# A change to a kernel

A Trainium2 kernel in Tile. Each change is traced through the code before it is run; then its result is given, and at the end why.

## The inputs

From the reference program:

~~~python
D_MODEL = 1024
BATCH = 1
SEQ = 256
DEPTH = 2
N_MIXERS = 2
N_HEADS = 8
HEAD_DIM = D_MODEL // N_HEADS
DIFF_HALF = HEAD_DIM // 2
MOBA_BLOCK = 256
MOBA_TOPK = 3
Q_BLOCK = 128
D_FF = -(-8 * D_MODEL // (3 * 256)) * 256
N_BUCKETS = 32
MAX_EXACT = N_BUCKETS // 2
MAX_DISTANCE = 2048
N_MOBA_LAYERS = (DEPTH + 1) // 2
N_DIFF_LAYERS = DEPTH // 2
RMS_EPS = 1e-6
NEG_INF = -1e30
DEPTH_2 = 1
N_MIXERS_2 = 3
CONF_CONV_WIDTH = 31
POOL_WINDOWS = (2, 4, 8, 16)
POOL_GROUPS = len(POOL_WINDOWS)
POOL_GROUP_DIM = D_MODEL // POOL_GROUPS
SHORT_CONV_WIDTH = 3
FFN_CONV_WIDTH = 3
D_FF_2 = 2816
LN_EPS = 1e-5
N_A = (DEPTH_2 + N_MIXERS_2 - 1) // N_MIXERS_2
N_B = (DEPTH_2 + N_MIXERS_2 - 2) // N_MIXERS_2
N_C = (DEPTH_2 + N_MIXERS_2 - 3) // N_MIXERS_2
_drawn_inputs = setup_inputs
def setup_inputs(seed=0):
    out = dict(first_inputs(seed))
    for name, value in second_inputs(seed + 1).items():
        if name != "x":
            out[name + "_2"] = value
    return out
def setup_inputs(seed=0):
    import zlib
    import numpy as np
    out = dict(_drawn_inputs(seed))
    spreads = {}
    factors = {'mod_b_2': 2.814,
     'norm_pre_mix_2': 5.671,
     'norm_post_mix_2': 6.04,
     'norm_pre_ffn_2': 4.676,
     'norm_post_ffn_2': 6.213,
     'a_pw1_b_2': 8.0,
     'a_dw_b_2': 7.641,
     'a_ln_g_2': 5.156,
     'a_ln_b_2': 8.0,
     'a_pw2_b_2': 8.0,
     'f_dw_b_2': 8.0}
    for name, (base, spread) in spreads.items():
        noise = np.random.default_rng([zlib.crc32(name.encode()), seed]).standard_normal(out[name].shape)
        drawn = base * np.exp(spread * noise) if base else spread * noise
        out[name] = __import__('jax').numpy.asarray(drawn.astype(out[name].dtype))
    for name, factor in factors.items():
        out[name] = (out[name] * factor).astype(out[name].dtype)
    return out
~~~

## The kernel

This version passes the check below.

~~~python
import math
from contextlib import ExitStack
import numpy as np
import concourse.bass as bass
import concourse.tile as tile
from concourse import mybir
from concourse.masks import make_identity
from concourse._compat import with_exitstack
F32 = mybir.dt.float32
F32R = mybir.dt.float32r
AF = mybir.ActivationFunctionType
ALU = mybir.AluOpType
PSUM = bass.MemoryType.PSUM
DRAM = bass.MemoryType.DRAM
P = 128
S = 256
D = 1024
NH = 8
DH = 128
FF = 2816
NK = D // P
EPS = 1e-6
LN_EPS = 1e-5
CW = 31
N_BUCKETS = 32
MAX_DISTANCE = 2048
BIG = 1e30
DVE_TILES = 2
PE_TILES = tuple(range(DVE_TILES, D // P))
UW = S + CW
def bucket_rows():
    exact = N_BUCKETS // 2
    rel = np.maximum(255 - np.arange(384), 0)
    nf = np.maximum(rel, 1).astype(np.float32)
    large = exact + (np.log(nf / np.float32(exact)) / np.float32(math.log(MAX_DISTANCE / exact))
                     * np.float32(N_BUCKETS - exact)).astype(np.int32)
    large = np.minimum(large, N_BUCKETS - 1)
    b = np.where(rel < exact, rel, large)
    return (b[None, :] == np.arange(N_BUCKETS)[:, None]).astype(np.float32)
@with_exitstack
def net(ctx: ExitStack, tc: tile.TileContext, a, out):
    nc = tc.nc
    def pool(name, bufs, **kw):
        return ctx.enter_context(tc.tile_pool(name=name, bufs=bufs, **kw))
    one = pool("one", 1)
    rawp = pool("rawp", 4)
    hlp = pool("hlp", 8)
    coef = pool("coef", 3)
    two = pool("two", 2)
    work = pool("work", 10)
    small = pool("small", 4)
    big = pool("big", 1)
    acc = pool("acc", 4, space=PSUM)
    up = pool("up", 2, space=PSUM)
    tr = pool("tr", 2, space=PSUM)
    dram = pool("dram", 1, space=DRAM)
    spare = ["v", "oh", "ol"]
    def load(parts):
        if spare:
            raw = big.tile([P, 2048], F32, name="raw0", tag=spare.pop())
        else:
            raw = rawp.tile([P, 2048], F32, name="raw")
        for dst, src in parts(raw):
            nc.sync.dma_start(dst, src)
        return raw
    def parked(*tags):
        rooms = []
        for tag in tags:
            if tag == "q":
                for _ in range(2):
                    t = two.tile([P, 1024], F32R, name="park", tag=tag)
                    rooms.append(t)
            else:
                t = big.tile([P, 2, 1024], F32R, name="park", tag=tag)
                rooms += [t[:, 0, :], t[:, 1, :]]
        return rooms
    def split(raw, blocks=False, rooms=None):
        pieces = []
        for j in range(2):
            r = raw[:, 1024 * j:1024 * j + 1024]
            if rooms:
                h, l = rooms[2 * j], rooms[2 * j + 1]
            else:
                h = hlp.tile([P, 1024], F32R, name="h")
                l = hlp.tile([P, 1024], F32R, name="l")
            if blocks:
                r = raw.rearrange("p (k n) -> p k n", k=8)[:, :, j * P:j * P + P]
                h, l = (t.rearrange("p (k n) -> p k n", k=8) for t in (h, l))
            nc.scalar.activation(h, r, AF.Copy)
            for k in (slice(0, 4), slice(4, 8)) if blocks else (slice(0, 512), slice(512, 1024)):
                nc.vector.tensor_sub(l[:, k], r[:, k], h[:, k].bitcast(F32))
            pieces.append((h, l))
        return pieces
    def rows_unit(w, k0, c0, rooms=None):
        return split(load(lambda raw: [(
            raw.rearrange("p (k n) -> p k n", k=2),
            w[k0 * P:k0 * P + 256, c0:c0 + 1024].rearrange("(k p) n -> p k n", p=P))]), rooms=rooms)
    def cols_unit(w, cols):
        width = 256 // len(cols)
        def parts(raw):
            v = raw.rearrange("p (k n) -> p k n", k=8)
            return [(v[:, :, i * width:i * width + width],
                     w[:, c:c + width].rearrange("(k p) n -> p k n", p=P))
                    for i, c in enumerate(cols)]
        return split(load(parts), blocks=True)
    def half_unit(w, q, cols, rooms=None):
        def parts(raw):
            v = raw.rearrange("p (k n) -> p k n", k=4)
            return [(v[:, :, i * 256:i * 256 + 256],
                     w[512 * q:512 * q + 512, c:c + 256].rearrange("(k p) n -> p k n", p=P))
                    for i, c in enumerate(cols)]
        return [tuple(t.rearrange("p (k n) -> p k n", k=2) for t in hl) for hl in split(load(parts), rooms=rooms)]
    def mm3(ps, lh, ll, rh, rl, start, stop):
        nc.tensor.matmul(ps, lh, rh, start=start, stop=False, skip_group_check=True)
        nc.tensor.matmul(ps, lh, rl, start=False, stop=False, skip_group_check=True)
        nc.tensor.matmul(ps, ll, rh, start=False, stop=stop, skip_group_check=True)
    ident = one.tile([P, P], F32, name="ident")
    make_identity(nc, ident)
    ones32 = one.tile([P, 32], F32, name="ones32")
    nc.vector.memset(ones32, 1.0)
    mhalf = one.tile([P, 1], F32, name="mhalf")
    nc.gpsimd.memset(mhalf, -0.5)
    x = one.tile([P, 2, D], F32, name="x")
    def silu_vec(src, name):
        c = one.tile([P, 8], F32, name=name + "_v")
        nc.sync.dma_start(c, src.rearrange("(p k) -> p k", p=P))
        cs = one.tile([P, 8], F32, name=name + "_s")
        nc.scalar.activation(cs, c, AF.Silu)
        return cs
    c1 = silu_vec(a["c"][0], "c1")
    c2 = silu_vec(a["c_2"][0], "c2")
    def halves(t):
        return [t[:, 0:512], t[:, 512:1024]]
    def bcast(vec):
        return bass.AP(tensor=vec.tensor, offset=vec.offset, ap=[[0, P], [1, D]])
    def bcast_coef(vec):
        t = coef.tile([P, D], F32, name="coef")
        nc.sync.dma_start(t, bcast(vec))
        return t
    scratch = dram.tile([18, D], F32, name="scratch")
    bquad = one.tile([P, 256], F32, name="bquad")
    gquad = one.tile([P, 256], F32, name="gquad")
    for t in (bquad, gquad):
        nc.gpsimd.memset(t, 0.0)
    def load_quad(vec, t):
        nc.sync.dma_start(t.rearrange("(g r) n -> g r n", r=32)[:, 0, :], vec.rearrange("(g n) -> g n", g=4))
        return t
    def mod_load(w, j, r):
        return load(lambda raw: [(
            raw.rearrange("p (k n) -> p k n", k=2),
            w[:, j * D:j * D + D].rearrange("(p k) n -> p k n", k=8)[:, 2 * r:2 * r + 2, :])])
    def mod_sum(w, j, c, init=None):
        t = None
        for r in range(4):
            raw = mod_load(w, j, r)
            for kk in range(2):
                k = 2 * r + kk
                src = raw[:, 1024 * kk:1024 * kk + 1024]
                if k == 0:
                    t = one.tile([P, D], F32, name="gemv")
                if k == 0 and init is None:
                    nc.vector.tensor_scalar(t, src, c[:, 0:1], None, op0=ALU.mult)
                else:
                    nc.vector.scalar_tensor_tensor(t, src, c[:, k:k + 1], t if k else init, op0=ALU.mult, op1=ALU.add)
            yield t if r == 3 else None
    def mod_finish(ps, b, j, g, slot):
        bq = load_quad(b[j * D:j * D + D], bquad)
        row = work.tile([P, 256], F32, name="row", tag="w")
        nc.vector.tensor_add(row, ps, bq)
        if g is not None:
            gq = load_quad(g, gquad)
            if j % 3 == 1:
                nc.vector.scalar_tensor_tensor(row, row, 1.0, gq, op0=ALU.add, op1=ALU.mult)
            else:
                nc.vector.tensor_mul(row, row, gq)
        nc.sync.dma_start(scratch[slot].rearrange("(g n) -> g n", g=4),
                          row.rearrange("(g r) n -> g r n", r=32)[:, 0, :])
    jobs = []
    for layer in range(3):
        if layer < 2:
            w, b, c = a["ada_w"][layer], a["ada_b"][layer], c1
            gains = [a["norm_g"][layer, i] for i in range(4)]
        else:
            w, b, c = a["mod_w_2"][0], a["mod_b_2"][0], c2
            gains = [a[n][0] for n in ("norm_pre_mix_2", "norm_post_mix_2", "norm_pre_ffn_2", "norm_post_ffn_2")]
        g_of = {0: None, 1: gains[0], 2: gains[1], 3: None, 4: gains[2], 5: gains[3]}
        for j in (1, 0, 2, 4, 3, 5):
            jobs.append((w, b, j, g_of[j], layer * 6 + j, c))
    done = set()
    def background():
        for w, b, j, g, slot, c in jobs[2:]:
            for t in mod_sum(w, j, c):
                if t is not None:
                    ps = tr.tile([P, 512], F32, name="tr")
                    for q in range(4):
                        nc.tensor.matmul(ps[32 * q:32 * q + 32, 0:256], ones32, t[:, 256 * q:256 * q + 256],
                                         start=True, stop=True, tile_position=(0, 32 * q), skip_group_check=True)
                    mod_finish(ps[:, 0:256], b, j, g, slot)
                    done.add(slot)
                yield
    bg = background()
    plan = {"left": 0, "slots": 0}
    def bg_plan(steps, slots):
        plan.update(left=steps, slots=slots)
    def bg_step():
        if plan["slots"] <= 0:
            return
        n = -(-plan["left"] // plan["slots"])
        plan["slots"] -= 1
        plan["left"] -= n
        for _ in range(n):
            next(bg, None)
    def fetch(layer, j):
        slot = layer * 6 + j
        while slot not in done:
            next(bg)
        return bcast_coef(scratch[slot])
    def first_coefs():
        ones = one.tile([1, P], F32, name="ones")
        nc.vector.memset(ones, 1.0)
        banks = [[acc.tile([P, 512], F32, name="acc") for _ in range(2)] for _ in range(2)]
        gains = [up.tile([P, 512], F32, name="up") for _ in range(2)]
        rows = [two.tile([1, D], F32, name="brow", tag="q") for _ in range(2)]
        grow = two.tile([1, D], F32, name="grow", tag="kk")
        def spread(ps, row, stop):
            for n in range(2):
                nc.tensor.matmul(ps[n], ones, row[:, 512 * n:512 * n + 512], start=True, stop=stop)
        def products(i):
            w, b, j, g, slot, c = jobs[i]
            for r in range(4):
                raw = mod_load(w, j, r)
                if i == r == 0:
                    for m in range(2):
                        nc.sync.dma_start(rows[m], b[None, jobs[m][2] * D:jobs[m][2] * D + D])
                    nc.sync.dma_start(grow, g[None, :])
                if r == 0:
                    spread(banks[i], rows[i], False)
                if i == 0 and r == 3:
                    for h in range(2):
                        nc.sync.dma_start(x[:, h, :], a["x"][0, h * P:h * P + P, :])
                for kk in range(2):
                    k = 2 * r + kk
                    for n in range(2):
                        c0 = 1024 * kk + 512 * n
                        nc.tensor.matmul(banks[i][n], c[:, k:k + 1].to_broadcast([P, P]), raw[:, c0:c0 + 512],
                                         start=False, stop=k == 7)
        products(0)
        spread(gains, grow, True)
        gain = coef.tile([P, D], F32, name="coef")
        A = coef.tile([P, D], F32, name="coef")
        for n in range(2):
            sl = slice(512 * n, 512 * n + 512)
            nc.scalar.activation(gain[:, sl], gains[n], AF.Copy)
            nc.vector.scalar_tensor_tensor(A[:, sl], banks[0][n], 1.0, gain[:, sl], op0=ALU.add, op1=ALU.mult)
        products(1)
        return halves(A), banks[1]
    nb = big.tile([P, NH, S], F32, name="nb")
    def bias_tiles():
        tab = two.tile([N_BUCKETS, NH], F32, name="tab", tag="kk")
        nc.sync.dma_start(tab, a["rel_bias"])
        hot = two.tile([N_BUCKETS, 384], F32, name="hot", tag="kk")
        nc.sync.dma_start(hot, a["hot"])
        ps = tr.tile([P, 512], F32, name="tr")
        nc.tensor.matmul(ps[:NH, 0:384], tab, hot, start=True, stop=True)
        u = two.tile([NH, 384], F32, name="urow", tag="kk")
        nc.vector.tensor_scalar(u, ps[:NH, 0:384], -1.0, None, op0=ALU.mult)
        nc.vector.memset(u[:, 256:384], BIG)
        d = dram.tile([NH, 384], F32, name="biasrows")
        nc.sync.dma_start(d, u)
        flip = work.tile([P, P], F32, name="flip", tag="w")
        nc.sync.dma_start(flip, a["flip"])
        for i in range(NH // 2):
            t = two.tile([P, 2, S], F32, name="toep", tag="kk")
            nc.sync.dma_start(t, bass.AP(tensor=d.tensor, offset=d.offset + 768 * i, ap=[[1, P], [384, 2], [1, S]]))
            ps = tr.tile([P, 512], F32, name="tr")
            nc.tensor.matmul(ps, flip, t.rearrange("p h n -> p (h n)"), start=True, stop=True)
            nc.scalar.activation(nb[:, 2 * i:2 * i + 2, :].rearrange("p h n -> p (h n)"), ps, AF.Copy)
    lam_init = 0.8 - 0.6 * math.exp(-0.3 * 1)
    nlam = one.tile([P, 1], F32, name="nlam")
    def lam_col():
        v = a["diff_lambda"][0]
        t = two.tile([P, 4, 64], F32, name="lamv", tag="kk")
        nc.sync.dma_start(t, bass.AP(tensor=v.tensor, offset=v.offset, ap=[[0, P], [64, 4], [1, 64]]))
        e = small.tile([P, 2], F32, name="lame")
        j = two.tile([P, 64], F32, name="lamj", tag="kk")
        for i in range(2):
            nc.vector.scalar_tensor_tensor(j, t[:, 2 * i, :], 1.0, t[:, 2 * i + 1, :], op0=ALU.mult, op1=ALU.mult,
                                           accum_out=e[:, i:i + 1])
        ex = small.tile([P, 2], F32, name="lamx")
        nc.scalar.activation(ex, e, AF.Exp)
        df = small.tile([P, 1], F32, name="lamd")
        nc.vector.tensor_sub(df, ex[:, 1:2], ex[:, 0:1])
        nc.vector.tensor_scalar(nlam, df, -lam_init, None, op0=ALU.add)
    vcol = one.tile([P, 41], F32, name="vcol")
    fcol = one.tile([P, 4, 44], F32, name="fcol")
    dcol = one.tile([P, DVE_TILES, CW], F32, name="dcol")
    def columns():
        r1 = two.tile([41, P], F32, name="rowsa", tag="kk")
        at = 0
        for v, n in ((a["a_pw1_b_2"][0], 16), (a["a_dw_b_2"][0], 8), (a["a_ln_g_2"][0], 8),
                     (a["a_ln_b_2"][0], 8), (a["diff_subln_g"][0], 1)):
            nc.sync.dma_start(r1[at:at + n, :], v.rearrange("(k p) -> k p", p=P))
            at += n
        ps = tr.tile([P, 512], F32, name="tr")
        nc.tensor.transpose(ps[:, :41], r1, ident[:41, :41])
        nc.vector.tensor_copy(vcol, ps[:, :41])
        nc.vector.tensor_scalar(vcol[:, 40:41], vcol[:, 40:41], 1.0 - lam_init, None, op0=ALU.mult)
        for i in range(4):
            rf = two.tile([44, P], F32, name="rowsf", tag="kk")
            v = a["f_dw_b_2"][0] if i == 3 else a["f_dw_w_2"][0, i]
            nc.sync.dma_start(rf, v.rearrange("(k p) -> k p", p=P))
            ps = tr.tile([P, 512], F32, name="tr")
            nc.tensor.transpose(ps[:, :44], rf, ident[:44, :44])
            nc.vector.tensor_copy(fcol[:, i, :], ps[:, :44])
        rd = two.tile([CW, DVE_TILES * P], F32, name="rowsd", tag="kk")
        nc.sync.dma_start(rd, a["a_dw_w_2"][0, :, 0:DVE_TILES * P])
        ps = tr.tile([P, 512], F32, name="tr")
        for t in range(DVE_TILES):
            nc.tensor.transpose(ps[:, t * CW:t * CW + CW], rd[:, t * P:t * P + P], ident[:CW, :CW])
        nc.vector.tensor_copy(dcol.rearrange("p t k -> p (t k)"), ps[:, :DVE_TILES * CW])
    sel = one.tile([P, 32], F32, name="sel")
    taps = one.tile([P, 8, 32], F32, name="taps")
    conv_lhs = {}
    def conv_taps():
        w = a["a_dw_w_2"][0]
        for j in range(4):
            rows = slice(32 * j, 32 * j + 32)
            nc.vector.tensor_copy(sel[rows, :], ident[rows, rows])
        for i in range(2):
            r = work.tile([P, 4, 32], F32, name="tapr", tag="w")
            if i == 1:
                nc.vector.memset(r[96:128, 3, :], 0.0)
            for q in range(4):
                m = 4 * i + q
                n = min(4, CW - 4 * m)
                nc.sync.dma_start(r[32 * q:32 * q + 32, 0:n, :],
                                  bass.AP(tensor=w.tensor, offset=w.offset + 4 * m * D, ap=[[32, 32], [D, n], [1, 32]]))
            ps = tr.tile([P, 512], F32, name="tr")
            nc.tensor.transpose(ps[:, 0:P], r.rearrange("p j c -> p (j c)"), ident)
            nc.vector.tensor_copy(taps[:, 4 * i:4 * i + 4, :].rearrange("p m t -> p (m t)"), ps[:, 0:P])
    def conv_weights(ts):
        for t in ts:
            i = PE_TILES.index(t)
            if i < 4:
                if i % 2 == 0:
                    base = big.tile([P, 2, 8, 4, 32], F32, name="dwl", tag=("oh", "ol")[i // 2])
                d = base[:, i % 2]
            elif i == 4:
                d = one.tile([P, 8, 4, 32], F32, name="dwl4", tag="gemv")
            else:
                d = coef.tile([P, 8, 4, 32], F32, name="dwl5", tag="coef")
            for m in range(8):
                nc.vector.tensor_tensor(d[:, m], taps[:, m, 4 * t:4 * t + 4].unsqueeze(2).to_broadcast([P, 4, 32]),
                                        sel[:, None, :].to_broadcast([P, 4, 32]), op=ALU.mult)
            conv_lhs[t] = d
    b_pw1, b_dw, ln_g, ln_b, subg = (vcol[:, i:j] for i, j in ((0, 16), (16, 24), (24, 32), (32, 40), (40, 41)))
    def squares(ss, i, src):
        junk = one.tile([P, 512], mybir.dt.bfloat16, name="junk")
        nc.scalar.activation(junk, src, AF.Square, scale=1.0 / 32, accum_out=ss[:, i:i + 1])
    def rstd_of(ss):
        v = small.tile([P, 1], F32, name="var")
        nc.gpsimd.tensor_scalar(v, ss[:, 0:1], ss[:, 1:2], EPS, op0=ALU.add, op1=ALU.add)
        r = small.tile([P, 1], F32, name="rstd")
        nc.gpsimd.tensor_tensor(r, v, mhalf, op=ALU.pow)
        return r
    def scaled(src, by):
        ss = small.tile([P, 2], F32, name="ss")
        ts = []
        for n in range(2):
            squares(ss, n, src[n])
            t = two.tile([P, 512], F32, name="hn")
            nc.vector.tensor_mul(t, src[n], by[n])
            ts.append(t)
        return ts, rstd_of(ss)
    def residual(h, ys, gate):
        ts, r = scaled(ys, halves(gate))
        for n in range(2):
            sl = slice(512 * n, 512 * n + 512)
            nc.vector.scalar_tensor_tensor(x[:, h, sl], ts[n], r, x[:, h, sl], op0=ALU.mult, op1=ALU.add)
    def new_T(name):
        th = big.tile([P, NK, S], F32R, name=name + "h")
        tl = big.tile([P, NK, S], F32R, name=name + "l")
        return th, tl
    def norm_T(h, scale, shift, T):
        ts, r = scaled(halves(x[:, h, :]), scale)
        for n, t in enumerate(ts):
            nc.vector.scalar_tensor_tensor(t, t, r, shift[n], op0=ALU.mult, op1=ALU.add)
        for n, t in enumerate(ts):
            ps = tr.tile([P, 512], F32, name="tr")
            for q in range(4):
                nc.tensor.transpose(ps[:, q * P:q * P + P], t[:, q * P:q * P + P], ident)
            v = ps.rearrange("p (k n) -> p k n", k=4)
            dst = [u[:, 4 * n:4 * n + 4, h * P:h * P + P] for u in T]
            nc.scalar.activation(dst[0], v, AF.Copy)
            nc.vector.tensor_sub(dst[1], v, dst[0].bitcast(F32))
    def tok(T, k, h):
        return [t[:, k, h * P:h * P + P] for t in T]
    def rows_matmul(ps, T, unit, k0, h, nk, ns=(0, 1)):
        last = k0 + 2 == nk
        order = [(i, n) for n in ns for i in range(2)] if last else [(i, n) for i in range(2) for n in ns]
        for i, n in order:
            lh, ll = tok(T, k0 + i, h)
            wh, wl = unit[i]
            sl = slice(512 * n, 512 * n + 512)
            mm3(ps[n], lh, ll, wh[:, sl], wl[:, sl], k0 + i == 0, k0 + i == nk - 1)
    def project(T, w, c0, tags=(), between=None, early=0):
        ps = [[acc.tile([P, 512], F32, name="acc") for _ in range(2)] for _ in range(2)]
        units = []
        for u in range(4):
            units.append(rows_unit(w, 2 * u, c0, parked(*tags) if u == 0 else None))
            bg_step()
            if u == 3:
                for e in range(early):
                    rows_matmul(ps[1], T, units[e], 2 * e, 1, NK)
                    between(3 + e)
            rows_matmul(ps[0], T, units[u], 2 * u, 0, NK)
            if between and u < 3:
                between(u)
        yield 0, ps[0]
        for n in range(2):
            for u in range(early, 4):
                rows_matmul(ps[1], T, units[u], 2 * u, 1, NK, (n,))
        yield 1, ps[1]
    def cols_matmul(ps, T, unit, between=None):
        for b, (wh, wl) in enumerate(unit):
            for k in range(NK):
                mm3(ps[:, b, :], wh[:, k, :], wl[:, k, :], T[0][:, k, :], T[1][:, k, :], k == 0, k == NK - 1)
            if between:
                between()
    def lead(T, w, cols, count):
        units, tiles = [], []
        def half(j, h):
            ps = up.tile([P, 512], F32, name="up")
            for i, (wh, wl) in enumerate(units[j]):
                for kk in range(2):
                    k = 2 * i + kk
                    lh, ll = tok(T, k, h)
                    mm3(ps, lh, ll, wh[:, kk, :], wl[:, kk, :], k == 0, k == NK - 1)
            nc.scalar.activation(tiles[j][:, h, :], ps, AF.Copy)
        for j in range(count):
            units.append([pc for q in range(2) for pc in half_unit(
                w, q, [c + 256 * j for c in cols], parked("v", "nb") if j == q == 0 else None)])
            t = two.tile([P, 2, 512], F32, name="led", tag="q")
            tiles.append(t)
            half(j, 0)
        for j in range(count):
            half(j, 1)
            for b in range(2):
                ps = tr.tile([P, 512], F32, name="tr")
                for i in range(2):
                    for h in range(2):
                        c0 = 256 * i + 128 * b
                        nc.tensor.transpose(ps[:, 256 * i + 128 * h:256 * i + 128 * h + 128],
                                            tiles[j][:, h, c0:c0 + 128], ident)
                yield ps.rearrange("p (b n) -> p b n", b=2)
    def col_blocks(T, w, cols, n, count=2):
        yield from lead(T, w, cols, count)
        for t in range(2 * count, n):
            ps = up.tile([P, 512], F32, name="up")
            pv = ps.rearrange("p (b n) -> p b n", b=2)
            cols_matmul(pv, T, cols_unit(w, [c + t * P for c in cols]))
            yield pv
    def block(diff, h, blk, q, kk, v, T):
        nk = P * (blk + 1)
        qs = slice(blk * P, blk * P + P)
        vs = slice(h * DH, h * DH + DH)
        nc2 = 2 if diff else 1
        ps = up.tile([P, 512], F32, name="up")
        mn = small.tile([P, 2], F32, name="mn")
        sm = small.tile([P, 2], F32, name="sm")
        e = []
        for c in range(nc2):
            sc = slice(c * nk, c * nk + nk)
            nc.tensor.matmul(ps[:, sc], q[:, c, qs] if diff else q[:, qs], kk[:, 0:nk], start=True, stop=True)
        for c in range(nc2):
            sc = slice(c * nk, c * nk + nk)
            s = work.tile([P, nk], F32, name="sc", tag="w")
            nc.vector.tensor_tensor_reduce(out=s, in0=ps[:, sc], in1=nb[:, h, S - nk:], scale=1.0, scalar=3.0e38,
                                           op0=ALU.add, op1=ALU.min, accum_out=mn[:, c:c + 1])
            nc.scalar.activation(s, s, AF.Exp, bias=mn[:, c:c + 1], scale=-1.0, accum_out=sm[:, c:c + 1])
            e.append(s)
        r = small.tile([P, 2], F32, name="rs")
        nc.vector.reciprocal(r[:, 0:nc2], sm[:, 0:nc2])
        if diff:
            rl = small.tile([P, 1], F32, name="rl")
            nc.vector.tensor_mul(rl, r[:, 1:2], nlam)
            nc.vector.tensor_scalar(e[1], e[1], rl, None, op0=ALU.mult)
            nc.vector.scalar_tensor_tensor(e[0], e[0], r[:, 0:1], e[1], op0=ALU.mult, op1=ALU.add)
        else:
            nc.vector.tensor_scalar(e[0], e[0], r[:, 0:1], None, op0=ALU.mult)
        yield
        pt = tr.tile([P, 512], F32, name="tr")
        for i in range(blk + 1):
            nc.tensor.transpose(pt[:, i * P:i * P + P], e[0][:, i * P:i * P + P], ident)
        et = work.tile([P, nk], F32, name="et", tag="w")
        nc.scalar.activation(et, pt[:, 0:nk], AF.Copy)
        po = up.tile([P, 512], F32, name="up")
        for i in range(blk + 1):
            lr = (v[:, i, vs], et[:, i * P:i * P + P])
            nc.tensor.matmul(po[:, 0:P], *(lr[::-1] if diff else lr), start=i == 0, stop=i == blk)
        if not diff:
            nc.scalar.activation(T[0][:, h, qs], po[:, 0:P], AF.Copy)
            nc.vector.tensor_sub(T[1][:, h, qs], po[:, 0:P], T[0][:, h, qs].bitcast(F32))
            return
        ss = small.tile([P, 1], F32, name="oss")
        junk = one.tile([P, 512], mybir.dt.bfloat16, name="junk")
        nc.scalar.activation(junk[:, 0:128], po[:, 0:P], AF.Square, accum_out=ss)
        var = small.tile([P, 1], F32, name="ovar")
        nc.gpsimd.tensor_scalar(var, ss, 1.0 / DH, EPS, op0=ALU.mult, op1=ALU.add)
        r = small.tile([P, 1], F32, name="orstd")
        nc.gpsimd.tensor_tensor(r, var, mhalf, op=ALU.pow)
        o = work.tile([P, P], F32, name="on", tag="w")
        nc.vector.tensor_scalar(o, po[:, 0:P], r, None, op0=ALU.mult)
        yield
        pn = tr.tile([P, 512], F32, name="tr")
        nc.tensor.transpose(pn[:, 0:P], o, ident)
        nc.scalar.activation(T[0][:, h, qs], pn[:, 0:P], AF.Identity, scale=subg)
        nc.vector.scalar_tensor_tensor(T[1][:, h, qs], pn[:, 0:P], subg, T[0][:, h, qs].bitcast(F32),
                                       op0=ALU.mult, op1=ALU.subtract)
    def attention(diff, T, w_qkv, w_o, first):
        v = big.tile([P, 2, D], F32, name="v")
        for h, ps in project(T, w_qkv, 2 * D, ("oh", "ol")):
            for n in range(2):
                nc.scalar.activation(v[:, h, 512 * n:512 * n + 512], ps[n], AF.Copy)
        O = new_T("o")
        pairs = []
        flight, waiting = [], []
        def advance(new=None):
            if new is not None:
                flight.append(new)
            for g in flight[::-1] if new is None else [new] + flight[-2::-1]:
                if next(g, flight) is flight:
                    flight.remove(g)
        def heads(i):
            q, kk = pairs[i]
            for blk in range(2):
                for hh in range(2):
                    waiting.append(lambda hh=hh, blk=blk: block(diff, 2 * i + hh, blk, q[:, hh], kk[:, hh], v, O))
        def step():
            if waiting:
                advance(waiting.pop(0)())
            elif flight:
                advance()
        for i in range(4):
            pq = acc.tile([P, 512], F32, name="acc")
            cols_matmul(pq.rearrange("p (b n) -> p b n", b=2), T, cols_unit(w_qkv, [256 * i]), step)
            bg_step()
            pv = pq.rearrange("p (b n) -> p b n", b=2)
            if diff:
                q = two.tile([P, 2, 2, S], F32, name="q")
                nc.gpsimd.memset(q[64:128, :, 0, :], 0.0)
                nc.gpsimd.memset(q[0:64, :, 1, :], 0.0)
                for cc in range(2):
                    rows = slice(64 * cc, 64 * cc + 64)
                    nc.scalar.activation(q[rows, :, cc, :], pv[rows], AF.Copy, scale=-64.0 ** -0.5)
            else:
                q = two.tile([P, 2, S], F32, name="q")
                nc.scalar.activation(q, pv, AF.Copy, scale=-float(DH) ** -0.5)
            pk = acc.tile([P, 512], F32, name="acc")
            cols_matmul(pk.rearrange("p (b n) -> p b n", b=2), T, cols_unit(w_qkv, [D + 256 * i]), step)
            bg_step()
            kk = two.tile([P, 2, S], F32, name="kk")
            nc.scalar.activation(kk, pk.rearrange("p (b n) -> p b n", b=2), AF.Copy)
            pairs.append((q, kk))
            heads(i)
        step()
        def between(u):
            step()
            while u == 3 and (waiting or flight):
                step()
        yield from project(O, w_o, 0, (), between, 1)
    def swiglu(T, w_in, w_out, hooks):
        NCH = FF // 256
        LAG = 2
        ups, hid, downs = {}, {}, {}
        banks = [[acc.tile([P, 512], F32, name="acc") for _ in range(2)] for _ in range(2)]
        def up_load(j):
            ups[j] = [pc for q in range(2) for pc in half_unit(w_in, q, [256 * j, FF + 256 * j],
                                                               parked("v", "q") if j == q == 0 else None)]
        def up_half(j, h):
            ps = up.tile([P, 512], F32, name="up")
            for i, (wh, wl) in enumerate(ups[j]):
                for kk in range(2):
                    k = 2 * i + kk
                    lh, ll = tok(T, k, h)
                    mm3(ps, lh, ll, wh[:, kk, :], wl[:, kk, :], k == 0, k == NK - 1)
            g = work.tile([P, 256], F32, name="sg", tag="w")
            nc.scalar.activation(g, ps[:, 0:256], AF.Silu)
            m = work.tile([P, 256], F32, name="m", tag="w")
            nc.vector.tensor_mul(m, g, ps[:, 256:512])
            hid[j, h] = m
        def turn(j, h):
            m = hid.pop((j, h))
            ps = tr.tile([P, 512], F32, name="tr")
            for i in range(2):
                nc.tensor.transpose(ps[:, i * P:i * P + P], m[:, i * P:i * P + P], ident)
            mh = work.tile([P, 2, P], F32R, name="mh", tag="w")
            ml = work.tile([P, 2, P], F32R, name="ml", tag="w")
            v = ps[:, 0:256].rearrange("p (b n) -> p b n", b=2)
            nc.scalar.activation(mh, v, AF.Copy)
            nc.vector.tensor_sub(ml, v, mh.bitcast(F32))
            hid[j, h] = (mh, ml)
        def down_half(j, h, ns=(0, 1)):
            mh, ml = hid[j, h]
            for n in ns:
                sl = slice(512 * n, 512 * n + 512)
                for b, (wh, wl) in enumerate(downs[j]):
                    mm3(banks[h][n], mh[:, b, :], ml[:, b, :], wh[:, sl], wl[:, sl],
                        j == 0 and b == 0, j == NCH - 1 and b == 1)
        for j in range(LAG):
            up_load(j)
            up_half(j, 0)
        for j in range(LAG):
            up_half(j, 1)
            turn(j, 0)
            turn(j, 1)
        late = []
        for j in range(LAG, NCH + LAG):
            if j < NCH:
                up_load(j)
                up_half(j, 0)
                up_half(j, 1)
                bg_step()
                if j in hooks:
                    hooks[j]()
            d = j - LAG
            downs[d] = rows_unit(w_out, 2 * d, 0)
            down_half(d, 0)
            if d < NCH - 3:
                down_half(d, 1)
            else:
                late.append(d)
            if j < NCH:
                turn(j, 0)
                turn(j, 1)
            bg_step()
        yield 0, banks[0]
        for n in range(2):
            for d in late:
                down_half(d, 1, (n,))
        yield 1, banks[1]
    def conformer(T, w1, w2, b2):
        lw = conv_lhs
        ud = dram.tile([D, UW], F32, name="ud")
        us = {}
        z = None
        for t, pv in enumerate(col_blocks(T, w1, [0, D], NK)):
            if t == 0:
                z = big.tile([P, NK, S], F32, name="z", tag="nb")
            if t == 4:
                conv_weights(PE_TILES[4:])
            sg = work.tile([P, S], F32, name="sg", tag="w")
            nc.scalar.activation(sg, pv[:, 1, :], AF.Sigmoid, bias=b_pw1[:, 8 + t:9 + t])
            if t in PE_TILES:
                u = two.tile([P, UW], F32, name="up", tag="kk")
            else:
                if not us:
                    ub = big.tile([P, DVE_TILES, UW], F32, name="ud", tag="v")
                u = us[t] = ub[:, t, :]
            nc.gpsimd.memset(u[:, 0:CW - 1], 0.0)
            nc.gpsimd.memset(u[:, S + CW - 1:], 0.0)
            nc.vector.scalar_tensor_tensor(u[:, CW - 1:S + CW - 1], pv[:, 0, :], b_pw1[:, t:t + 1], sg,
                                           op0=ALU.add, op1=ALU.mult)
            if t in PE_TILES:
                nc.sync.dma_start(ud[t * P:t * P + P, :], u)
        def conv_dve(ts):
            for t in ts:
                nc.scalar.activation(z[:, t, :], us[t][:, 0:S], AF.Identity, scale=dcol[:, t, 0:1],
                                     bias=b_dw[:, t:t + 1])
            for i in range(1, CW):
                for t in ts:
                    nc.vector.scalar_tensor_tensor(z[:, t, :], us[t][:, i:i + S], dcol[:, t, i:i + 1], z[:, t, :],
                                                   op0=ALU.mult, op1=ALU.add)
        ends = {}
        def conv_pe(t, h):
            ur = hlp.tile([P, 4, P + 28], F32, name="ur", tag="hl"[t % 2])
            for j in range(4):
                src = ud[t * P:t * P + P, h * P + j:]
                nc.sync.dma_start(ur[32 * j:32 * j + 32], bass.AP(tensor=ud.tensor, offset=src.offset,
                                                                ap=[[UW, 32], [32 * UW, 4], [1, P + 28]]))
            ps = acc.tile([P, 512], F32, name="acc")
            for m in range(8):
                for g in range(4):
                    mm = nc.tensor.matmul(ps[32 * g:32 * g + 32, 0:P], lw[t][:, m, g, :], ur[:, g, 4 * m:4 * m + P],
                                          start=m == 0, stop=m == 7, tile_position=(0, 32 * g), skip_group_check=True)
            ends[t, h] = mm.ins
            nc.scalar.activation(z[:, t, h * P:h * P + P], ps[:, 0:P], AF.Identity, bias=b_dw[:, t:t + 1])
        G = new_T("t")
        def ln_stats(h):
            hs = slice(h * P, h * P + P)
            pss = []
            st = small.tile([P, 2, 6], F32, name="bst")
            for n in range(2):
                ps = tr.tile([P, 512], F32, name="tr")
                for q in range(4):
                    with tc.issue_after(ends[max(PE_TILES[0], min(PE_TILES[-1], 4 * n + q + 2)), h]):
                        nc.tensor.transpose(ps[:, q * P:q * P + P], z[:, 4 * n + q, hs], ident)
                nc.vector.bn_stats(st[:, n, :], ps)
                pss.append(ps)
            mv = small.tile([P, 2], F32, name="bmv")
            nc.vector.bn_aggr(mv, st)
            var = small.tile([P, 1], F32, name="var")
            nc.gpsimd.tensor_scalar(var, mv[:, 1:2], LN_EPS, None, op0=ALU.add)
            r = small.tile([P, 1], F32, name="rstd")
            nc.gpsimd.tensor_tensor(r, var, mhalf, op=ALU.pow)
            ts = []
            for n in range(2):
                t = two.tile([P, 512], F32, name="hn")
                nc.vector.tensor_scalar(t, pss[n], mv[:, 0:1], r, op0=ALU.subtract, op1=ALU.mult)
                ts.append(t)
            return ts
        def ln_apply(h, ts):
            hs = slice(h * P, h * P + P)
            for n, t in enumerate(ts):
                ps = up.tile([P, 512], F32, name="up")
                sv = two.tile([P, 4, P], F32, name="sv", tag="kk")
                for q in range(4):
                    nc.tensor.transpose(ps[:, q * P:q * P + P], t[:, q * P:q * P + P], ident)
                for q in range(4):
                    k = 4 * n + q
                    nc.scalar.activation(sv[:, q, :], ps[:, q * P:q * P + P], AF.Silu, scale=ln_g[:, k:k + 1],
                                         bias=ln_b[:, k:k + 1])
                dst = [g[:, 4 * n:4 * n + 4, hs] for g in G]
                nc.scalar.activation(dst[0], sv, AF.Copy)
                nc.vector.tensor_sub(dst[1], sv, dst[0].bitcast(F32))
        conv_dve(range(DVE_TILES))
        for t in PE_TILES:
            conv_pe(t, 0)
        ts = ln_stats(0)
        for t in PE_TILES[:3]:
            conv_pe(t, 1)
        ln_apply(0, ts)
        for t in PE_TILES[3:]:
            conv_pe(t, 1)
        ts = ln_stats(1)
        def between(u):
            if u == 1:
                ln_apply(1, ts)
        bb = two.tile([P, D], F32, name="bb", tag="q")
        nc.sync.dma_start(bb, bcast(b2))
        for h, ps in project(G, w2, 0, (), between):
            ys = []
            for n in range(2):
                y = two.tile([P, 512], F32, name="y", tag="kk")
                nc.vector.tensor_add(y, ps[n], bb[:, 512 * n:512 * n + 512])
                ys.append(y)
            yield h, ys
    def conv_ffn(T, w_up, w_down):
        NT = FF // P
        banks = [[acc.tile([P, 512], F32, name="acc") for _ in range(2)] for _ in range(2)]
        hid, downs = {}, {}
        blocks = col_blocks(T, w_up, [0, FF], NT)
        def up_tile(t):
            pv = next(blocks)
            zz = two.tile([P, 2, S], F32, name="zz", tag="q")
            for b in range(2):
                f = b * 22 + t
                nc.scalar.activation(zz[:, b, :], pv[:, b, :], AF.Identity, scale=fcol[:, 2, f:f + 1],
                                     bias=fcol[:, 3, f:f + 1])
                for i in range(2):
                    lag = 2 - i
                    nc.vector.scalar_tensor_tensor(zz[:, b, lag:], pv[:, b, 0:S - lag], fcol[:, i, f:f + 1],
                                                   zz[:, b, lag:], op0=ALU.mult, op1=ALU.add)
            g = work.tile([P, 256], F32, name="sg", tag="w")
            nc.scalar.activation(g, zz[:, 0, :], AF.Silu)
            m = work.tile([P, 256], F32, name="m", tag="w")
            nc.vector.tensor_mul(m, g, zz[:, 1, :])
            mh = work.tile([P, S], F32R, name="mh", tag="w")
            ml = work.tile([P, S], F32R, name="ml", tag="w")
            nc.scalar.activation(mh, m, AF.Copy)
            nc.vector.tensor_sub(ml, m, mh.bitcast(F32))
            hid[t] = (mh, ml)
        def down_half(t, h, ns=(0, 1)):
            mh, ml = (m[:, h * P:h * P + P] for m in hid[t])
            wh, wl = downs[t // 2][t % 2]
            for n in ns:
                sl = slice(512 * n, 512 * n + 512)
                mm3(banks[h][n], mh, ml, wh[:, sl], wl[:, sl], t == 0, t == NT - 1)
        late = []
        LAG = 2
        for t in range(NT + LAG):
            if t < NT:
                up_tile(t)
                bg_step()
            d = t - LAG
            if d >= 0:
                if d % 2 == 0:
                    downs[d // 2] = rows_unit(w_down, d, 0)
                down_half(d, 0)
                if d < NT - 4:
                    down_half(d, 1)
                else:
                    late.append(d)
        yield 0, banks[0]
        for n in range(2):
            for d in late:
                down_half(d, 1, (n,))
        yield 1, banks[1]
    first = first_coefs()
    T = new_T("t")
    for h in range(2):
        norm_T(h, first[0], first[1], T)
    bias_tiles()
    lam_col()
    hooks = ({4: columns, 6: conv_taps}, {5: lambda: conv_weights(PE_TILES[0:2]), 7: lambda: conv_weights(PE_TILES[2:4])})
    stages = []
    for layer in range(2):
        w_qkv, w_o = ((a["moba_w_qkv"][0], a["moba_w_o"][0]), (a["diff_w_qkv"][0], a["diff_w_o"][0]))[layer]
        stages.append((layer, 2, lambda T, l=layer, q=w_qkv, o=w_o: attention(l == 1, T, q, o, l == 0)))
        stages.append((layer, 5, lambda T, l=layer: swiglu(T, a["ffn_w_in"][l], a["ffn_w_out"][l], hooks[l])))
    stages.append((2, 2, lambda T: conformer(T, a["a_pw1_w_2"][0], a["a_pw2_w_2"][0], a["a_pw2_b_2"][0])))
    stages.append((2, 5, lambda T: conv_ffn(T, a["f_up_w_2"][0], a["f_down_w_2"][0])))
    plans = ((12, 12), (20, 20), (4, 12), (24, 20), (0, 0), (4, 8))
    for i, (layer, gate, run) in enumerate(stages):
        bg_plan(*plans[i])
        for h, ys in run(T):
            if h == 0:
                g = fetch(layer, gate)
                if i + 1 < len(stages):
                    l2, j2 = (layer, 3) if gate == 2 else (layer + 1, 0)
                    scale, shift = halves(fetch(l2, j2 + 1)), halves(fetch(l2, j2))
                    T = new_T("o" if i == 4 else "t")
            residual(h, ys, g)
            if i + 1 < len(stages):
                norm_T(h, scale, shift, T)
            else:
                for n in range(2):
                    sl = slice(512 * n, 512 * n + 512)
                    nc.sync.dma_start(out[0, h * P:h * P + P, sl], x[:, h, sl])
_INS = ["x", "c", "rel_bias", "ada_w", "ada_b", "norm_g", "moba_w_qkv", "moba_w_o", "diff_w_qkv", "diff_w_o",
        "diff_lambda", "diff_subln_g", "ffn_w_in", "ffn_w_out", "c_2", "mod_w_2", "mod_b_2", "norm_pre_mix_2",
        "norm_post_mix_2", "norm_pre_ffn_2", "norm_post_ffn_2", "a_pw1_w_2", "a_pw1_b_2", "a_dw_w_2", "a_dw_b_2",
        "a_ln_g_2", "a_ln_b_2", "a_pw2_w_2", "a_pw2_b_2", "f_up_w_2", "f_dw_w_2", "f_dw_b_2", "f_down_w_2"]
def kernel(**inputs):
    import concourse.bacc as _bacc
    from concourse.bass_utils import run_bass_kernel_spmd as _run
    nc = _bacc.Bacc("TRN2", target_bir_lowering=False, num_devices=1)
    arrays, aps = {}, {}
    host = {n: np.ascontiguousarray(inputs[n]) for n in _INS}
    host["hot"] = bucket_rows()
    host["flip"] = np.ascontiguousarray(np.eye(P, dtype=np.float32)[::-1])
    for n, v in host.items():
        arrays[f"in_{n}_dram"] = v
        aps[n] = nc.dram_tensor(f"in_{n}_dram", v.shape, mybir.dt.from_np(v.dtype), kind="ExternalInput").ap()
    out = nc.dram_tensor("out_0_dram", (1, S, D), F32, kind="ExternalOutput").ap()
    with tile.TileContext(nc) as tc:
        net(tc, aps, out)
    r = _run(nc, [arrays], core_ids=[0])
    return r.results[0]["out_0_dram"]
~~~

## The check

Each version is built for the chip and then run in the instruction-level simulator with its race detector on. The run must end, and the outputs must be finite and agree with the reference within bounds. A version can fail by a data race, a semaphore race, a deadlock, NaN or inf, wrong values, a read of memory that it has not written, or a refusal by the build. The simulator fills memory that was never written with NaN and refuses most reads of bytes that still belong to an earlier tile. Tile gives a tile its slot at its first write; tiles of one tag take their slots in the order in which the code first writes them, while other ready work may be reordered; a deadlock over slots is found when the kernel is built. The race detector takes semaphore waits and drains, with what follows from them, as order. Queue order serves between TensorE's matmuls and transposes, except in the row-tile case below; on another engine it does not order a compute instruction's write after an earlier compute instruction's read, whatever the distance. It also counts as data races, when nothing orders them, two engines on one PSUM bank and 32-partition quadrant, reads included; two matmuls from different row tiles of one tiling mode into one bank and quadrant; and two Pool instructions in which different Q7 cores both read or both write the same 16 partitions, the cores being counted from each operand's start partition. A wait on an engine's compute instruction covers its earlier compute instructions. Most reads of SBUF or PSUM bytes last written under another tensor's name are refused, padding included.

## Change 1, to the kernel above

~~~diff
--- before.py
+++ after.py
@@ -215,45 +215,59 @@
         while slot not in done:
             next(bg)
         return bcast_coef(scratch[slot])
-    def first_coefs():
-        ones = one.tile([1, P], F32, name="ones")
+    def first_coefs(T):
+        ones = two.tile([P, P], F32, name="ones", tag="kk")
         nc.vector.memset(ones, 1.0)
-        banks = [[acc.tile([P, 512], F32, name="acc") for _ in range(2)] for _ in range(2)]
-        gains = [up.tile([P, 512], F32, name="up") for _ in range(2)]
         rows = [two.tile([1, D], F32, name="brow", tag="q") for _ in range(2)]
         grow = two.tile([1, D], F32, name="grow", tag="kk")
-        def spread(ps, row, stop):
+        def spread(row, k, start=True, stop=True, ps=None):
+            ps = ps or [acc.tile([P, 512], F32, name="acc") for _ in range(2)]
             for n in range(2):
-                nc.tensor.matmul(ps[n], ones, row[:, 512 * n:512 * n + 512], start=True, stop=stop)
-        def products(i):
+                nc.tensor.matmul(ps[n], ones[0:k, :], row[:, 512 * n:512 * n + 512], start=start, stop=stop)
+            return ps
+        def sums(i):
             w, b, j, g, slot, c = jobs[i]
+            t = (one, coef)[i].tile([P, D], F32, name="first", tag=("gemv", "coef")[i])
             for r in range(4):
-                raw = mod_load(w, j, r)
+                raw = load(lambda raw: [(
+                    raw[:, 1024 * kk:1024 * kk + 1024],
+                    w[:, j * D:j * D + D].rearrange("(p k) n -> p k n", k=8)[:, 2 * r + kk, :]) for kk in range(2)])
                 if i == r == 0:
                     for m in range(2):
                         nc.sync.dma_start(rows[m], b[None, jobs[m][2] * D:jobs[m][2] * D + D])
                     nc.sync.dma_start(grow, g[None, :])
-                if r == 0:
-                    spread(banks[i], rows[i], False)
-                if i == 0 and r == 3:
+                if i == 0 and r == 2:
                     for h in range(2):
                         nc.sync.dma_start(x[:, h, :], a["x"][0, h * P:h * P + P, :])
                 for kk in range(2):
                     k = 2 * r + kk
-                    for n in range(2):
-                        c0 = 1024 * kk + 512 * n
-                        nc.tensor.matmul(banks[i][n], c[:, k:k + 1].to_broadcast([P, P]), raw[:, c0:c0 + 512],
-                                         start=False, stop=k == 7)
-        products(0)
-        spread(gains, grow, True)
+                    for n in range(2) if r == 3 else range(1):
+                        sl = slice(512 * n, 512 * n + 512) if r == 3 else slice(0, 1024)
+                        src = raw[:, 1024 * kk:1024 * kk + 1024][:, sl]
+                        if k == 0:
+                            nc.vector.tensor_scalar(t, src, c[:, 0:1], None, op0=ALU.mult)
+                        else:
+                            nc.vector.scalar_tensor_tensor(t[:, sl], src, c[:, k:k + 1], t[:, sl], op0=ALU.mult, op1=ALU.add)
+                yield t
+        gps = spread(grow, 1)
         gain = coef.tile([P, D], F32, name="coef")
+        for n in range(2):
+            nc.scalar.activation(gain[:, 512 * n:512 * n + 512], gps[n], AF.Copy)
+        aps = spread(rows[0], 1, True, False)
+        t = list(sums(0))[-1]
+        spread(t, P, False, True, aps)
         A = coef.tile([P, D], F32, name="coef")
-        for n in range(2):
-            sl = slice(512 * n, 512 * n + 512)
-            nc.scalar.activation(gain[:, sl], gains[n], AF.Copy)
-            nc.vector.scalar_tensor_tensor(A[:, sl], banks[0][n], 1.0, gain[:, sl], op0=ALU.add, op1=ALU.mult)
-        products(1)
-        return halves(A), banks[1]
+        for r, t in enumerate(sums(1)):
+            if r == 0:
+                for n in range(2):
+                    sl = slice(512 * n, 512 * n + 512)
+                    nc.vector.scalar_tensor_tensor(A[:, sl], aps[n], 1.0, gain[:, sl], op0=ALU.add, op1=ALU.mult)
+                sps = spread(rows[1], 1, True, False)
+            if r == 1:
+                part = scaled(halves(x[:, 0, :]), halves(A))
+        spread(t, P, False, True, sps)
+        for h in range(2):
+            norm_T(h, halves(A), sps, T, None if h else part)
     nb = big.tile([P, NH, S], F32, name="nb")
     def bias_tiles():
         tab = two.tile([N_BUCKETS, NH], F32, name="tab", tag="kk")
@@ -381,8 +395,8 @@
         th = big.tile([P, NK, S], F32R, name=name + "h")
         tl = big.tile([P, NK, S], F32R, name=name + "l")
         return th, tl
-    def norm_T(h, scale, shift, T):
-        ts, r = scaled(halves(x[:, h, :]), scale)
+    def norm_T(h, scale, shift, T, part=None):
+        ts, r = part or scaled(halves(x[:, h, :]), scale)
         for n, t in enumerate(ts):
             nc.vector.scalar_tensor_tensor(t, t, r, shift[n], op0=ALU.mult, op1=ALU.add)
         for n, t in enumerate(ts):
@@ -796,10 +810,8 @@
             for d in late:
                 down_half(d, 1, (n,))
         yield 1, banks[1]
-    first = first_coefs()
     T = new_T("t")
-    for h in range(2):
-        norm_T(h, first[0], first[1], T)
+    first_coefs(T)
     bias_tiles()
     lam_col()
     hooks = ({4: columns, 6: conv_taps}, {5: lambda: conv_weights(PE_TILES[0:2]), 7: lambda: conv_weights(PE_TILES[2:4])})
~~~

### Trace

1. The diff, hunk by hunk.
- `first_coefs()` becomes `first_coefs(T)`. `ones` grows from `[1, P]` in pool `one` to `[P, P]` in pool `two`, tag `kk`. The eager `banks` and `gains` lists go, so `up` is no longer used here.
- `spread` takes `(row, k, start, stop, ps)`, makes two `acc` tiles when no `ps` is given, and uses `ones[0:k, :]` as stationary operand.
- `products(i)` becomes the generator `sums(i)`: Vector accumulation into `t` (tag `gemv` in `one` for i=0, tag `coef` for i=1), two DMAs per load, x loaded at r == 2, and a `yield t` per r. The DMAs of `rows` and `grow` stay inside under `i == r == 0`.
- The driver is reordered: `gps = spread(grow, 1)`, the `gain` copies, `aps = spread(rows[0], ...)`, then `list(sums(0))`, the closing `spread`, and the `sums(1)` loop with A, `sps` and `part`. `norm_T` is called from within.
- `norm_T` gains `part=None`, and the caller makes `T` first.

2. Slots of tag `kk` (two). `ones` is first written by `nc.vector.memset(ones, 1.0)`, and `grow` by its DMA. That is two tiles in two slots. The next `kk` tiles come in `bias_tiles`, after the last reader of `ones`, `spread(t, P, False, True, sps)`. `grow` takes 4096 bytes per partition and `ones` 512, so the slot size does not grow. No slot cycle arises here from the count alone.

3. Slots of `coef` (three). First writes in code order are `gain`, then `first` of `sums(1)` at k == 0, then `A` after the first yield. Three tiles fit in three slots. Later `bcast_coef` tiles follow the releases of these. Closed by `coef = pool("coef", 3)`.

4. Banks of `acc` (four). `gps` takes two and `aps` two. `sps` is the third pair, first written at r == 0 of `sums(1)`. It needs the `gps` pair, whose readers are the two `AF.Copy` activations into `gain`, issued earlier. In code order the `aps` pair is closed by `spread(t, P, False, True, aps)` and read into `A` before `sps` starts. No open accumulation group shares a bank with another open one, so no `first_mm` clears the bits of a group still open. The stop flags are right: bias with start, sums with stop.

5. Arithmetic of `sums`. For r=0, k=0: `tensor_scalar` writes all 1024 columns. k=1 to 5 add over `slice(0, 1024)`. For r=3, k=6 and 7 run in two 512-column halves, each with `src` cut by the same `sl`. Eight products accumulate per partition. `ones` with K=128 then sums over partitions and replicates the total to 128 rows, as the broadcast-coefficient matmuls did. The values would agree if the bias rows were right.

6. When do the bytes of `grow` arrive? The only line that writes it is `nc.sync.dma_start(grow, g[None, :])`, inside `sums`. Since `sums` contains `yield t`, it is a generator, and calling it runs nothing; its body starts when something iterates it. The first iteration is `t = list(sums(0))[-1]`. The driver in order is:
- `gps = spread(grow, 1)`
- the two `AF.Copy` into `gain`
- `aps = spread(rows[0], 1, True, False)`
- `t = list(sums(0))[-1]`

So the two matmuls with moving operand `grow[:, 0:512]` and `grow[:, 512:1024]` are traced while no write of `grow` has been traced.

7. Could another write cover it? `grow` is `two.tile([1, D], ..., tag="kk")`, made just above, with no memset. The memset before it goes to `ones`, another tile in another slot. Nothing else names `grow`. The suspicion stands.

8. Could dependency tracking move the DMA forward? Tile derives dependencies from the order of accesses. A read followed by a write is write-after-read, so the DMA must wait for the matmuls, never the other way. Reordering of ready work cannot repair it. At the time of the read the tile has not even had its first write, so it has no slot of its own filled with data.

9. The same question for `rows[0]`. Its DMA, `nc.sync.dma_start(rows[m], b[None, ...])`, is in the same block under `i == r == 0`. `aps = spread(rows[0], 1, True, False)` precedes `list(sums(0))`, so it too is read before it is written. `rows[1]` is different: `spread(rows[1], 1, True, False)` runs in the `sums(1)` loop, long after that DMA, so it is in order. In the earlier code `products(0)` issued the row DMAs before `spread(banks[i], rows[i], False)`, and `spread(gains, grow, True)` came after `products(0)`. The reorder removed that.

10. Remaining places. x is loaded at r == 2 of `sums(0)` and read by `scaled(halves(x[:, 0, :]), halves(A))` in `sums(1)`: ordered. `part` holds two `hn` tiles and a `rstd`; `norm_T(0, ...)` uses them before h=1 makes new ones. `sps` as `shift` is the one PSUM tensor input of its `scalar_tensor_tensor`, with `t` in SBUF and `r` a pointer scalar. The Trainium skill's PSUM page limits a VectorE instruction to one PSUM tensor input, so this is legal.

11. How the fault would show. The matmul consumes bytes of a tile that nothing has written: either the tool refuses the read of an unwritten tile, or the simulator finds NaN-filled or foreign bytes there. NaN in `gain` would be the downstream effect; a builder that cannot place a tile before its first write would refuse or stall. The printed lines do not show which tool speaks first, but the cause is a read before any write on every schedule.

12. Weighing. Slots, banks, flags and arithmetic close. The read of `grow` ahead of its DMA is met first and is certain, and `rows[0]` repeats it. The forecast is a failure by reading memory never written.

Verdict before the run: it reads memory that it has not written, or goes out of bounds (chance of passing: 3 in 100).

### Result

The version read memory that it had not written, or went out of bounds.

~~~text
RuntimeError: Attempt to read data for sbuf tensor grow_126 (id: 28) accessed memory that's uninitialized
~~~

## Trying a fix

Steps 6 and 9 found this fault. The message's `grow_126` is the `grow` tile of step 6, refused as uninitialized SBUF; id 28 is only its identifier. A repair must start `sums(0)` before either row is read, because `rows[0]` has the same slip.

~~~diff
--- before.py
+++ after.py
@@ -250,4 +250,6 @@
                             nc.vector.scalar_tensor_tensor(t[:, sl], src, c[:, k:k + 1], t[:, sl], op0=ALU.mult, op1=ALU.add)
                 yield t
+        head = sums(0)
+        next(head)
         gps = spread(grow, 1)
         gain = coef.tile([P, D], F32, name="coef")
@@ -255,5 +257,5 @@
             nc.scalar.activation(gain[:, 512 * n:512 * n + 512], gps[n], AF.Copy)
         aps = spread(rows[0], 1, True, False)
-        t = list(sums(0))[-1]
+        t = list(head)[-1]
         spread(t, P, False, True, aps)
         A = coef.tile([P, D], F32, name="coef")
~~~

`next(head)` traces the first load, the DMAs of both `rows` tiles and `grow`, and products 0 and 1, before any `spread`. `list(head)` then yields three times more and ends with the same `t`, so all eight products are counted once. The `coef` tiles remain three in three slots, and `sps` takes the `gps` banks after the `gain` copies. A second fault hidden behind the first read remains possible, but none is apparent. Chance of passing: 90 in 100.

The patched version passed the check.

The run confirms that starting `sums(0)` first gives both rows a write ahead of their reads; nothing was run on a chip. The patch cures the fault and keeps the early `gain` copies. It gives up only their place ahead of all of `sums(0)`: the first load and products 0 and 1 are now traced first. Moving the row and `grow` DMAs into the driver, ahead of `gps`, would be another place to mend, so the sentence before the patch that a repair must start `sums(0)` first was too strict: only the DMAs have to be traced before the reads.

## Why change 1 failed

Calling a generator function runs none of its body; the body advances only when iterated, and Tile takes dependencies from the order in which accesses are traced. A DMA traced after a read is a write after a read and cannot supply it. Before the change `products(0)` was a plain call ahead of `spread(gains, grow, True)`.

The result on a chip would be wrong too: the matmul would multiply whatever bytes SBUF held, and the gain and bias would be wrong (not run).

The trace in hindsight. Steps 6 to 8 decided it, and they hold. Step 9 named a second fault, the early read of `rows[0]`; the patched version lacks it, since `next(head)` traces the row DMAs before `spread` is first called. Step 11 left open which symptom would come first; the message settles it as an uninitialized read, ahead of any NaN. The closures on `kk`, `coef` and `acc` slots (2, 3 and 4) are supported by the patched version, which keeps those tiles and passed.

To carry over. When a function that also writes tiles becomes a generator, or its caller is reordered, find for each tile the caller reads whether its first write lies in a generator body that has not yet been advanced past that write at the read.
